# A change to a kernel

A Trainium2 kernel in Tile. Each change is traced through the code before it is run; then its result is given, and at the end why.

## The inputs

From the reference program:

~~~python
D_MODEL = 2048
BATCH = 1
SEQ = 256
DEPTH = 1
DEC_BATCH = 8
DEC_SEQ = 1
PAST_LEN = 2048
PAGE_SIZE = 128
SSD_HEADS = 32
SSD_HEAD_DIM = 64
SSD_WIDTH = SSD_HEADS * SSD_HEAD_DIM
SSD_STATE = 128
SSD_GROUPS = 4
SSD_HPG = SSD_HEADS // SSD_GROUPS
SSD_CONV = 4
SSD_CHUNK = 128
SSD_CONV_DIM = SSD_WIDTH + 2 * SSD_GROUPS * SSD_STATE
SC_WIDTH = 2048
SC_CONV = 3
PEER_HEADS = 8
PEER_KEYS = 128
PEER_EXPERTS = PEER_KEYS * PEER_KEYS
PEER_DKEY = 256
PEER_TOPK = 16
PEER_BLOCK = 128
PLE_DIM = 256
ALPHA = (2 * DEPTH) ** 0.25
BETA = (8 * DEPTH) ** -0.25
LN_EPS = 1e-5
RMS_EPS = 1e-5
IN_SPLITS = [SSD_WIDTH, SSD_CONV_DIM, SSD_HEADS, SC_WIDTH, SC_WIDTH, SC_WIDTH, D_MODEL, D_MODEL]
IN_COLS = sum(IN_SPLITS)
IN_OFFSETS = list(np.cumsum(IN_SPLITS)[:-1].tolist())
kernel_name = "hybrid_ssd_shortconv_peer_step"
~~~

The reference program's inputs, by name, type and shape:

~~~text
x_prompt: float32 [1, 256, 2048]
x_sample: float32 [8, 1, 2048]
p_prompt: float32 [1, 1, 256, 256]
p_sample: float32 [1, 8, 1, 256]
state_ssm: float32 [1, 8, 32, 64, 128]
state_ssd_conv: float32 [1, 8, 3, 3072]
state_shortconv: float32 [1, 8, 2, 2048]
w_in: float32 [1, 2048, 15392]
ssd_conv_w: float32 [1, 4, 3072]
ssd_conv_b: float32 [1, 3072]
ssd_dt_bias: float32 [1, 32]
ssd_a_log: float32 [1, 32]
ssd_d: float32 [1, 32]
ssd_norm_w: float32 [1, 2048]
sc_conv_w: float32 [1, 3, 2048]
w_branch_ssd: float32 [1, 2048, 2048]
w_branch_sc: float32 [1, 2048, 2048]
w_out: float32 [1, 2048, 2048]
ln1_g: float32 [1, 2048]
ln1_b: float32 [1, 2048]
peer_wq: float32 [1, 2048, 2048]
peer_keys1: float32 [1, 8, 128, 128]
peer_keys2: float32 [1, 8, 128, 128]
peer_u: float32 [1, 16384, 2048]
peer_v: float32 [1, 16384, 2048]
ln2_g: float32 [1, 2048]
ln2_b: float32 [1, 2048]
ple_gate_w: float32 [1, 2048, 2048]
ple_proj_w: float32 [1, 256, 2048]
~~~

## The kernel

This version passes the check below. Parts that the changes do not touch are left out, as marked.

~~~python
import math
from contextlib import ExitStack
import numpy as np
import concourse.bass as bass
import concourse.tile as tile
from concourse import mybir
from concourse._compat import with_exitstack
F = mybir.dt.float32
R = mybir.dt.float32r
U32 = mybir.dt.uint32
AF = mybir.ActivationFunctionType
OP = mybir.AluOpType
AX = mybir.AxisListType
D = 2048
PT = 256
NS = 8
T = PT + NS
TW = T + 2
NSP = 56
TD = T - NSP
KB = 16
HEADS = 32
GRP = 4
CH = 128
PADW = 3 + PT + 4 * NS
CONVW = PADW - 3
PH = 8
TOPK = 16
ALPHA = 2.0 ** 0.25
LN_EPS = 1e-5
RMS_EPS = 1e-5
NEG = -3.0e38
Z0, XS0, B0, C0, SB0, SC0, SH0, GA0, GB0 = 0, 16, 32, 36, 40, 56, 72, 88, 104
P_CW, P_CB, P_SW, P_D, P_NW, P_G1, P_B1, P_G2, P_B2, P_N = 0, 96, 120, 168, 184, 200, 216, 232, 248, 264
NE = 128
ECH = 8
STEP = 4
TB = 32
NB, TR = divmod(TD, TB)
U_ORDER = list(range(16, 125)) + list(range(16)) + list(range(125, 128))
DT_AT = list(range(KB - 2)) + [KB - 1, KB - 2]
GR = ((0, 32), (32, 16), (48, 8))
@with_exitstack
def hybrid_step(ctx: ExitStack, tc: tile.TileContext, xT, pT, w_in, w_dt, w_bs, w_bc, w_o, w_q, w_pg, w_pp,
                uT, vP, uR, vR, keysT, par, hpar, hist, h0, eye, tri, iota, fold, yT, o_hp, o_hs, o_cp, o_cs, o_sp, o_ss):
    nc = tc.nc
    te, ve, ac, gp, sy = nc.tensor, nc.vector, nc.scalar, nc.gpsimd, nc.sync
    cpool = ctx.enter_context(tc.tile_pool(name="cpool", bufs=1))
    wpool = ctx.enter_context(tc.tile_pool(name="wpool", bufs=1))
    blk_stack = ExitStack()
    ctx.push(blk_stack)
    blk = blk_stack.enter_context(tc.tile_pool(name="blk", bufs=1))
    dram = ctx.enter_context(tc.tile_pool(name="dram", bufs=1, space=bass.MemoryType.DRAM))
    psum = ctx.enter_context(tc.tile_pool(name="psum", bufs=1, space=bass.MemoryType.PSUM))
    bg_stack = ExitStack()
    ctx.push(bg_stack)
    BG = {"pool": bg_stack.enter_context(tc.tile_pool(name="bgp", bufs=1, space=bass.MemoryType.PSUM)), "n": 4}
    ctx.enter_context(tc.manual_schedule())
    NBLK = 13
    def block(name, dt=F, width=T):
        return blk.tile([128, width], dt, name=name, tag="b", bufs=NBLK)
    PR = {"left": []}
    def open_pairs(w):
        PR["stack"] = ExitStack()
        ctx.push(PR["stack"])
        PR["pool"] = PR["stack"].enter_context(tc.tile_pool(name="pairs" + str(w), bufs=1, side="right"))
        PR["w"], PR["left"] = w, []
    def pair(name):
        w = PR["w"]
        if not PR["left"]:
            t = quad(name)
            PR["left"] = [t[:, q * 2 * w:(q + 1) * 2 * w] for q in range(4)]
        return PR["left"].pop(0)
    def quad(name, dt=R):
        return PR["pool"].tile([128, 8 * PR["w"]], dt, name=name, tag="pr", bufs=KB // 4)
    open_pairs(T)
    class Blocks:
        def __init__(self, name, n, side=None, width=T):
            self.width = width
            self.stack = ExitStack()
            ctx.push(self.stack)
            self.pool = self.stack.enter_context(tc.tile_pool(name=name, bufs=1, side=side))
            self.name, self.n = name, n
        def __call__(self, name, dt=F, width=T):
            return self.pool.tile([128, self.width], dt, name=name, tag=self.name, bufs=self.n)[:, :width]
        def close(self):
            self.stack.close()
    def bank(name):
        return BG["pool"].tile([128, 512], F, name=name, tag="bg", bufs=BG["n"])
    cpar = cpool.tile([128, P_N], F, name="cpar")
    chp = cpool.tile([32, 2], F, name="chp")
    ident = cpool.tile([128, 128], F, name="ident")
    iot = cpool.tile([128, 128], F, name="iot")
    far = cpool.tile([128, TOPK], F, name="far")
    cst = cpool.tile([128, 2], F, name="cst")
    o2048 = cpool.tile([128, 128], F, name="o2048")
    o128 = cpool.tile([128, 128], F, name="o128")
    fld = cpool.tile([128, NSP], F, name="fld")
    x1sp = cpool.tile([128, KB, NSP], F, name="x1sp")
    sidx = cpool.tile([128, NSP], U32, name="sidx")
    scf = cpool.tile([128, NSP], F, name="scf")
    shid = cpool.tile([128, NSP], F, name="shid")
# ... lines 103 to 106 left out
    def col(base, j):
        return cpar[:, base + j:base + j + 1]
    order = []
    wt, his, los = {}, {}, {}
    st = {"dma": 0, "split": 0, "n": 3}
    NW = 3
    wfree = [wpool.tile([128, 2048], F, name=f"w{q}") for q in range(NW)]
    hifree = [wpool.tile([128, 1024], R, name=f"whi{q}") for q in range(4)]
    lofree = [wpool.tile([128, 1024], R, name=f"wlo{q}") for q in range(4)]
    def fetch(upto_i):
        while st["dma"] < min(upto_i + 1, 2 * len(order)) and (st["dma"] % 2 or wfree):
            i = st["dma"]
            if i % 2 == 0:
                st["w"] = wfree.pop(0)
            w, src = st["w"], order[i // 2]
            n = 1 if i < 4 else 2
            q = i % 2
            sy.dma_start(out=w[:, q * 1024:(q + n) * 1024], in_=src[:, q * 1024:(q + n) * 1024])
            for k in range(n):
                wt[i + k] = w[:, (q + k) * 1024:(q + k + 1) * 1024], w
            st["dma"] += n
    def split_w():
        while hifree and st["split"] < 2 * len(order):
            i = st["split"]
            fetch(i)
            w, whole = wt.pop(i)
            hi, lo = hifree.pop(0), lofree.pop(0)
            ac.copy(hi, w)
            ve.tensor_tensor(lo, w, hi.bitcast(F), OP.subtract)
            his[i], los[i] = hi, lo
            if i % 2:
                wfree.append(whole)
            st["split"] += 1
    tasks = []
    later = []
    clock = {"t": 0, "credit": 0.0, "in": False}
    def defer(n, fn):
        later.append((clock["t"] + n, fn))
    def soon(fn):
        defer(1 if clock["in"] else 2, fn)
    def tick(budget):
        clock["t"] += 1
        clock["in"] = True
        background(budget)
        clock["in"] = False
# ... lines 152 to 172 left out
    def spawn(gen, first=False):
        tk = {"gen": gen, "wait": 0}
        tasks.insert(0 if first else len(tasks), tk)
        return tk
    class Grid:
        def __init__(self):
            self.t = clock["t"]
        def __call__(self, n):
            self.t = max(self.t + n, clock["t"])
            return ("w", self.t - clock["t"])
    def run_out(tk):
        while tk in tasks:
            tick(1e9)
    def halves(ap):
        return ap.rearrange("p (a t) -> p a t", a=2)
    def even_odd(ap):
        return ap.rearrange("p (t a) -> p a t", a=2)
    def in_turn(ap):
        return ap.rearrange("p (a t) -> p t a", a=2)
    def split_later(src, name, new, hs, ls):
        h = new(name + "h", R)
        l = new(name + "l", R)
        hs.append(h)
        ls.append(l)
        def parts():
            ac.copy(halves(h), even_odd(src))
            ve.tensor_tensor(halves(l), even_odd(src), halves(h.bitcast(F)), OP.subtract)
        soon(parts)
        return h, l
    pos = {"i": 0}
    def half_mm(ps, i, kbs, xh, xl, first, last, m=128):
        hi, lo = his[i], los[i]
        n = len(kbs)
        if i < 2:
            for q0 in (0, 4):
                if i:
                    dt_mm(8 + q0, 12 + q0)
                for w, x in ((hi, xh), (hi, xl), (lo, xh)):
                    for q in range(q0, q0 + 4):
                        te.matmul(ps, w[:, q * 128:q * 128 + m], in_turn(x[kbs[q]]),
                                  start=(first and q == 0 and x is xh and w is hi), stop=(last and q == n - 1 and w is lo))
            return
        for q, kb in enumerate(kbs):
            wh, wl = hi[:, q * 128:q * 128 + m], lo[:, q * 128:q * 128 + m]
            vh, vl = in_turn(xh[kb]), in_turn(xl[kb])
            te.matmul(ps, wh, vh, start=(first and q == 0), stop=False)
            te.matmul(ps, wh, vl, start=False, stop=False)
            te.matmul(ps, wl, vh, start=False, stop=(last and q == n - 1))
    def next_half():
        i = pos["i"]
        pos["i"] += 1
        fetch(i + 2 * st["n"] - 1)
        split_w()
        return i
    def done_half(i):
        hifree.append(his.pop(i))
        lofree.append(los.pop(i))
    def col_block(xh, xl, evac, budget=1.3, width=T):
        ps = psum.tile([128, TW], F, name="mm", tag="mm", bufs=4)[:, :width]
        for half in range(2):
            i = next_half()
            half_mm(ps, i, range(half * 8, half * 8 + 8), xh, xl, half == 0, half == 1)
            done_half(i)
            if half == 1:
                evac(ps)
            tick(budget)
    def pair_block(xp, evac, budget, ps=None, first=True, last=True):
        if ps is None:
            ps = psum.tile([128, 512], F, name="mm", tag="mm", bufs=4)[:, :2 * TD]
        for half in range(2):
            i = next_half()
            hi, lo = his[i], los[i]
            for q in range(8):
                kb = half * 8 + q
                ws = slice(q * 128, q * 128 + 128)
                both = in_turn(xp[kb])
                one = xp[kb].rearrange("p (a o t) -> p o t a", a=2, o=2)[:, 0]
                if kb < KB - 1:
                    te.matmul(ps, hi[:, ws], both, start=(first and kb == 0), stop=False)
                te.matmul(ps[:, :TD], lo[:, ws], one, start=False, stop=False)
                if kb == KB - 1:
                    te.matmul(ps, hi[:, ws], both, start=False, stop=last)
            done_half(i)
            if half == 1 and last:
                evac(ps)
            tick(budget)
    def cols(w, c):
        order.append(w[c])
    xbc_order = list(range(16, 24)) + list(range(16))
    for b in xbc_order:
# ... lines 263 to 281 left out
    for c in range(ECH):
        for db in range(KB):
            cols(vP, c * KB + db)
    order.extend([w_pp[q] for q in range(2)])
    for j in range(16):
        cols(w_pg, j)
    xs_stack = ExitStack()
    ctx.push(xs_stack)
    xin = xs_stack.enter_context(tc.tile_pool(name="xin", bufs=1, side="right"))
    xq, x_h, x_l = [], [], []
    def load_x(q):
        xt = xin.tile([128, 4 * T], F, name=f"xin{q}")
        sy.dma_start(out=xt, in_=xT[:, 4 * q:4 * q + 4, :].rearrange("p b t -> p (b t)"))
        xq.append(xt)
    def split_x(q):
        t = quad("x").rearrange("p (q a t) -> p q a t", q=4, a=2)
        src = xq[q].rearrange("p (q t) -> p q t", q=4)
        for k in ((0, 1), (1, 4)) if q == 0 else ((0, 4),) if q == 1 else ((0, 2), (2, 4)):
            k = slice(*k)
            ac.copy(t[:, k, 0], src[:, k])
            ve.tensor_tensor(t[:, k, 1], src[:, k], t[:, k, 0].bitcast(F), OP.subtract)
        for k in range(4):
            x_h.append(t[:, k, 0])
            x_l.append(t[:, k, 1])
    wd_w = wfree.pop(0)
    wd = wd_w[:, 0:512]
    sy.dma_start(out=wd, in_=w_dt)
    load_x(0)
    load_x(1)
    fetch(1)
    load_x(2)
    load_x(3)
    fetch(3)
    ac.dma_start(out=chp, in_=hpar)
    ab = Blocks("ab", 48)
    early = ctx.enter_context(ExitStack())
    hp = early.enter_context(tc.tile_pool(name="hp", bufs=1))
    hst = hp.tile([128, 832], F, name="hst")
    tri01 = hp.tile([128, 128], F, name="tri01")
    for t, a in ((cpar, par), (hst, hist), (ident, eye), (tri01, tri), (iot, iota), (fld, fold)):
        sy.dma_start(out=t, in_=a)
    wdt = hifree.pop()
    wdp = wdt.rearrange("p (b a h) -> p b a h", b=KB, a=2)
    wdv = wd.rearrange("p (b h) -> p b h", b=KB)
    ac.copy(wdp[:, :, 0], wdv)
    ve.tensor_tensor(wdp[:, :, 1], wdv, wdp[:, :, 0].bitcast(F), OP.subtract)
    wfree.append(wd_w)
    split_x(0)
    split_x(1)
    keep = hifree.pop()
    split_w()
    hifree.append(keep)
    split_x(2)
    split_x(3)
    xs_stack.close()
    psd = psum.tile([128, TW], F, name="psd", tag="mm", bufs=4)
    def dt_mm(k0, k1):
        for k in range(k0, k1, 4):
            for q, x in enumerate((x_h, x_l)):
                for kb in range(k, k + 4):
                    at = DT_AT.index(kb) * 64
                    m = 128 if kb != DT_AT[-1] else 64
                    te.matmul(psd[:m, :T], wdt[:, at:at + m], in_turn(x[kb]),
                              start=(kb == 0 and q == 0), stop=(kb == KB - 1 and q == 1))
# ... lines 346 to 348 left out
    dt_mm(0, 8)
    ep = early.enter_context(tc.tile_pool(name="early", bufs=1))
    after = block("after", width=128)
    ones128 = block("ones", width=128)
    hst_c = hst[:, 0:576].rearrange("p (b s j) -> p b s j", b=24, s=NS)
    hst_s = hst[:, 576:832].rearrange("p (b s j) -> p b s j", b=16, s=NS)
    ncp = ep.tile([128, 24, 3], F, name="ncp")
    ncs = ep.tile([128, 24, NS, 3], F, name="ncs")
    nsp = ep.tile([128, 16, 2], F, name="nsp")
    nss = ep.tile([128, 16, NS, 2], F, name="nss")
    NPAD = 3
    pads = []
    for i in range(NPAD):
        pd = ep.tile([128, PADW], F, name=f"pad{i}")
        gp.memset(pd[:, 0:3], 0.0)
        pads.append(pd)
    gp.memset(ones128, 1.0)
    def pad_samples(pd, n=4):
        return pd[:, PADW - 4 * NS:].rearrange("p (s j) -> p s j", j=4)
    S = {}
    acs_d = dram.tile([HEADS, PT], F, name="acs_d")
    bc_d = dram.tile([2 * GRP * NS, 128], F, name="bc_d")
    half = ep.tile([32, 128], F, name="half")
    mine = ep.tile([32, 16], F, name="mine")
    two = ep.tile([32, 2], F, name="two")
    def dt_masks():
        heads = ident[:32, :32].rearrange("p (j a) -> p a j", a=2)
        gp.tensor_tensor(mine, heads[:, 0], heads[:, 1], OP.add)
        ve.tensor_reduce(two, heads, AX.X, OP.add)
        gp.tensor_copy(half.rearrange("p (a q) -> p a q", a=2), two[:, :, None].to_broadcast([32, 2, 64]))
    def dt_chain():
        gp.tensor_scalar(after, tri01, -1.0, 1.0, OP.mult, OP.add)
        gp.tensor_scalar(far, iot[:, 0:TOPK], 256.0, None, OP.mult)
        v = block("dtv")[:32, :T]
        ac.activation(v, psd[:32, :T], AF.Identity, bias=chp[:, 0:1])
        e = block("dte")[:32, :T]
        ac.copy(e, psd[32:64, :T])
        ve.tensor_tensor(v, v, e, OP.add)
        a = ep.tile([32, 1], F, name="acol")
# ... lines 388 to 395 left out
        t = block("dtt")[:32, :T]
# ... lines 397 to 413 left out
        ve.tensor_scalar(dta, dt, a, None, OP.mult)
        ones = na
        ve.memset(ones, 1.0)
        yield 1.2
        dt_masks()
        acs = block("acs")[:32, :PT]
        for c in range(2):
            sl = slice(c * CH, (c + 1) * CH)
            ve.tensor_tensor_scan(acs[:, sl], ones[:, sl], dta[:, sl], 0.0, OP.mult, OP.add)
        defer(3, lambda: sy.dma_start(out=acs_d, in_=acs))
        ds = ep.tile([32, 2, NS], F, name="ds")
        ve.tensor_copy(ds[:, 0, :], dt[:, PT:])
        yield 1.0
        yield ("w", 2)
        ps = bank("dtp")
        for q, src in enumerate((acs[:, :CH], acs[:, CH:], dt[:, :CH], dt[:, CH:PT], dta[:, :CH], dta[:, CH:PT])):
            te.transpose(ps[:, q * 32:(q + 1) * 32], src, ident[:32, :32])
        tcol = ep.tile([128, 7, 32], F, name="tcol")
        ac.copy(tcol[:, 0:6].rearrange("p q h -> p (q h)"), ps[:, 0:192])
        yield ("w", 2)
        pr = bank("dtr")
        te.matmul(pr[:, 0:32], after, tcol[:, 4], start=True, stop=True)
        te.matmul(pr[:, 32:64], after, tcol[:, 5], start=True, stop=True)
        te.matmul(pr[:, 64:96], ones128, tcol[:, 5], start=True, stop=True)
        yield ("w", 1)
        ac.activation(ds[:, 1, :], dta[:, PT:], AF.Exp)
        dec = block("dec", width=96).rearrange("p (q h) -> p q h", h=32)
        ac.activation(dec.rearrange("p q h -> p (q h)"), pr[:, 0:96], AF.Exp)
        ve.tensor_tensor(tcol[:, 5], dec[:, 0], tcol[:, 2], OP.mult)
        ve.tensor_tensor(tcol[:, 6], dec[:, 1], tcol[:, 3], OP.mult)
        ve.tensor_tensor(tcol[:, 4], tcol[:, 5], dec[:, 2], OP.mult)
        dsj = ep.tile([32, 16, 2, NS], F, name="dsj")
# ... lines 446 to 452 left out
        dexp = ep.tile([128, 16, 2, NS], F, name="dexp")
        ac.copy(dexp.rearrange("p j a s -> p (j a s)"), pe[:, 0:256])
        S["dexp"] = dexp
        yield 0.5
    padno = {"n": 0}
    BT, CT, XS = {}, {}, {}
    def conv_evac(b):
        def f(ps):
            pd = pads[padno["n"] % NPAD]
            padno["n"] += 1
            ac.copy(pd[:, 3:3 + PT], ps[:, :PT])
            sv = pad_samples(pd)
            gp.tensor_copy(sv[:, :, 0:3], hst_c[:, b])
            ac.copy(sv[:, :, 3], ps[:, PT:])
            acc = ep.tile([128, CONVW], F, name="cacc", tag="cacc", bufs=2)
            ac.activation(acc, pd[:, 0:CONVW], AF.Copy, scale=col(P_CW, b * 4))
            for j in range(1, 4):
                ve.scalar_tensor_tensor(acc, pd[:, j:j + CONVW], col(P_CW, b * 4 + j), acc, OP.mult, OP.add)
            gp.tensor_copy(ncp[:, b, :], pd[:, PT:PT + 3])
            gp.tensor_copy(ncs[:, b], sv[:, :, 1:4])
            o = ab("xs") if b < 16 else block("bc")
            def act():
                ac.activation(o[:, :PT], acc[:, :PT], AF.Silu, bias=col(P_CB, b))
                ac.activation(o[:, PT:], acc[:, PT + 3:PT + 3 + 4 * (NS - 1) + 1:4], AF.Silu, bias=col(P_CB, b))
                dst = XS if b < 16 else BT if b < 20 else CT
                dst[b if b < 16 else b % 4] = o
            soon(act)
        return f
    Y = {}
    ysum = ep.tile([128, 16, NS], F, name="ysum")
    hp_v = o_hp.rearrange("(b p) n -> p b n", p=128)
    def bc_rows():
        while len(BT) + len(CT) < 8:
            yield ("w", 1)
        both = ep.tile([128, 128], F, name="smp")
        gp.memset(both[:, 64:128], 0.0)
        smp = both[:, 0:64].rearrange("p (g s a) -> p g s a", g=GRP, a=2)
        for g in range(GRP):
            gp.tensor_copy(smp[:, g, :, 0], BT[g][:, PT:])
            gp.tensor_copy(smp[:, g, :, 1], CT[g][:, PT:])
        yield ("w", 2)
        ps = bank("bcr")
        te.transpose(ps[:, :128], both, ident)
        r = ep.tile([64, 128], F, name="bcs")
        ac.copy(r, ps[:64, :128])
        gp.dma_start(out=bc_d, in_=r)
        S["bc"] = 1
        yield 0.2
    def ssd_group(g):
        tcol = S["tcol"]
        hs = slice(8 * g, 8 * g + 8)
        ar = []
        for c in range(2):
            a = ep.tile([128, 8, CH], F, name="arow", tag="arow", bufs=3)
# ... lines 507 to 510 left out
        for c in range(2):
            sl = slice(c * CH, (c + 1) * CH)
            te.transpose(ps[:, sl], BT[g][:, sl], ident)
            te.matmul(ps[:, 256 + c * CH:256 + (c + 1) * CH], BT[g][:, sl], CT[g][:, sl], start=True, stop=True)
# ... lines 515 to 522 left out
        for c in range(2):
# ... lines 524 to 528 left out
            for nm, q in ((("xt", 2 + c), ("xf", 4), ("xp", 5)) if c == 0 else (("xt", 2 + c), ("xf", 6))):
                t = ep.tile([128, 512], F, name=nm, tag=nm, bufs=1 if nm == "xp" else 2)
# ... lines 531 to 539 left out
        ce = ep.tile([128, 8, CH], F, name="ce", tag="arow", bufs=3)
# ... lines 541 to 556 left out
        for q in range(4):
            sl = slice(q * 128, (q + 1) * 128)
            te.matmul(pf[:, sl], xf[0][:, sl], btok[:, 0], start=True, stop=False)
            te.matmul(pf[:, sl], xf[1][:, sl], btok[:, 1], start=False, stop=True)
# ... lines 561 to 571 left out
        py = [bank("g5") for _ in range(2)]
        for q in range(4):
            for a in range(2):
                hl = 2 * q + a
                ks = slice(hl * 64, hl * 64 + 64)
                o = py[q // 2][64 * a:64 * a + 64, (q % 2) * 256:(q % 2) * 256 + 256]
                te.matmul(o[:, :CH], xt[0][:, ks], ar[0][:, hl], start=True, stop=True)
# ... lines 579 to 588 left out
    def ssd_samples():
        while len(XS) < 4 or "dexp" not in S or "bc" not in S:
            yield ("w", 1)
        dexp = S["dexp"]
        xds, hts, bcs = {}, {}, {}
        units = [(g, s, a) for g in range(GRP) for s in range(NS) for a in range(2)]
        n = len(units)
        def rows(t, u):
            g, s, a = units[u]
            return t[s, 512 * g + 256 * a:512 * g + 256 * a + 256, :].rearrange("(q p) n -> p q n", p=128)
        u = 0
        while u < n + 5:
            if 0 <= u - 5:
                gp.dma_start(out=rows(o_hs, u - 5), in_=hts.pop(u - 5))
            if 0 <= u - 4 < n:
                v = u - 4
                g, s, a = units[v]
                for q in range(2):
                    jk = ab("jk", width=128)
                    ve.scalar_tensor_tensor(jk, hts[v][:, q], 1.0, bcs[v // 2][:, 1], OP.mult, OP.mult,
                                            accum_out=ysum[:, 4 * g + 2 * a + q, s:s + 1])
                if (s, a) == (NS - 1, 1):
                    for q in range(4):
                        j = 4 * g + q
                        ve.scalar_tensor_tensor(XS[j][:, PT:], XS[j][:, PT:], col(P_D, j), ysum[:, j], OP.mult, OP.add)
            if 0 <= u - 3 < n:
                v = u - 3
                g, s, a = units[v]
                for q in range(2):
                    ve.scalar_tensor_tensor(hts[v][:, q], bcs[v // 2][:, 0], xds[g][:, 2 * a + q, s:s + 1],
                                            hts[v][:, q], OP.mult, OP.add)
            if 0 <= u - 2 < n:
                v = u - 2
                g, s, a = units[v]
                for q in range(2):
                    ac.activation(hts[v][:, q], hts[v][:, q], AF.Copy, scale=dexp[:, 4 * g + 2 * a + q, 1, s:s + 1])
            if u < n:
                g, s, a = units[u]
                while 4 * g + 3 not in XS:
                    yield ("w", 1)
                if (s, a) == (0, 0):
                    xd = ep.tile([128, 4, NS], F, name="xd", tag="xd", bufs=2)
                    for q in range(4):
                        ve.tensor_tensor(xd[:, q], XS[4 * g + q][:, PT:], dexp[:, 4 * g + q, 0], OP.mult)
                    xds[g] = xd
                h = ep.tile([128, 2, 128], F, name="h0t", tag="h0t", bufs=8)
                sy.dma_start(out=h, in_=rows(h0, u))
                hts[u] = h
                if a == 0:
                    b = ab("bcb", width=256)
                    sy.dma_start(out=b, in_=bass.AP(tensor=bc_d.tensor, offset=bc_d.offset + (u // 2) * 256,
                                                    ap=[[0, 128], [1, 256]]))
                    bcs[u // 2] = b.rearrange("p (a n) -> p a n", a=2)
            u += 1
            yield 0.45
            yield ("w", 1 + u % 2)
    def ssd_all():
        for g in range(GRP):
            while len(XS) < 16 or "dexp" not in S:
                yield ("w", 1)
            yield from ssd_group(g)
    def dt_rest():
        hifree.append(wdt)
        spawn(dt_chain(), True)
    defer(2, dt_rest)
    for n, b in enumerate(xbc_order):
        col_block(x_h, x_l, conv_evac(b), 0.9)
# ... lines 656 to 662 left out
    SCB = {}
    def sc_c(j):
        def f(ps):
            t = block("scc")
            ac.copy(t, ps)
            SCB[j] = t
        return f
    def sc_h(j):
        def f(ps):
            pd = pads[padno["n"] % NPAD]
            padno["n"] += 1
            c = SCB.pop(j)
            ve.tensor_tensor(pd[:, 3:3 + PT], ps[:, :PT], c[:, :PT], OP.mult)
# ... lines 676 to 678 left out
            acc = ep.tile([128, CONVW], F, name="cacc", tag="cacc", bufs=2)
# ... lines 680 to 686 left out
    def sc_b(j):
        def f(ps):
            acc = SCB.pop(j)
            t = block("ybf")
            ve.tensor_tensor(t[:, :PT], ps[:, :PT], acc[:, :PT], OP.mult)
            ve.tensor_tensor(t[:, PT:], ps[:, PT:], acc[:, PT + 3:PT + 3 + 4 * (NS - 1) + 1:4], OP.mult)
            split_later(t, "yb", ab, yb_h, yb_l)
        return f
    for j in range(16):
        col_block(x_h, x_l, sc_c(j))
        col_block(x_h, x_l, sc_h(j))
        col_block(x_h, x_l, sc_b(j))
    gp.dma_start(out=o_sp, in_=nsp)
    gp.dma_start(out=o_ss, in_=nss)
# ... lines 701 to 706 left out
    def z_evac(j):
        def f(ps):
# ... lines 709 to 712 left out
            def square():
                s = block("ysq")
                ac.activation(s, Y[j], AF.Square)
                if j % 4 == 0:
                    sq[g] = s
                else:
                    ve.tensor_tensor(sq[g], sq[g], s, OP.add)
            soon(square)
        return f
    def rms():
# ... lines 723 to 739 left out
    for j in range(16):
        col_block(x_h, x_l, z_evac(j))
    rms_task = spawn(rms())
    SG, MB = {}, {}
    mx_h, mx_l = [], []
    def sig_evac(j):
        def f(ps):
            t = mblock("sg")
            ac.activation(t, ps, AF.Sigmoid)
            SG[j] = t
        return f
    def bc_evac(j):
        def f(ps):
            t = SG.pop(j)
            ve.tensor_tensor(t, ps, t, OP.mult)
            MB[j] = t
        return f
    def bs_evac(j):
        def f(ps):
            t = SG.pop(j)
            ve.tensor_tensor(t, ps, t, OP.mult)
            ve.tensor_tensor(t, t, MB.pop(j), OP.add)
            split_later(t, "mx", ab, mx_h, mx_l)
        return f
    for j in range(16):
        col_block(x_h, x_l, sig_evac(j))
        col_block(yb_h, yb_l, bc_evac(j))
    while tasks:
        tick(1.3)
    for j in range(16):
        col_block(x_h, x_l, sig_evac(j))
        col_block(ya_h, ya_l, bs_evac(j))
    mblock.close()
    class Norm:
        def __init__(self, g_base, b_base, name, new, block, w=T):
# ... lines 775 to 780 left out
            h = cpool.tile([128, 16, 2], R, name=name + "gbh")
            l = cpool.tile([128, 16, 2], R, name=name + "gbl")
            ac.copy(h, src)
            ve.tensor_tensor(l, src, h.bitcast(F), OP.subtract)
            self.gb = [h.bitcast(F), l.bitcast(F)]
            self.s0 = None
# ... lines 787 to 791 left out
        def pilot(self):
            ps = bank("pil")
            te.matmul(ps[:, :self.w], o128, self.s0[:, :self.w], start=True, stop=True)
            self.c = self.block("pc")
            ac.copy(self.c[:, :self.w], ps[:, :self.w])
            for s in self.first:
                self.gather(s)
        def gather(self, s):
            j = len(self.d)
            w = self.w
            beside = w < T
            ve.tensor_tensor(s[:, :w], s[:, :w], self.c[:, :w], OP.subtract)
            self.d.append(s[:, :T])
            h, l = self.new(self.name)
# ... lines 806 to 810 left out
            def on_act():
                ac.activation(hv, sv, AF.Copy, scale=col(self.g, j))
                ac.activation(q, s[:, :w], AF.Square)
                if j == 0:
                    if beside:
                        a = lp.tile([128, 2, w], F, name="da", tag="as", bufs=3)
# ... lines 817 to 823 left out
            def on_dve():
                ve.scalar_tensor_tensor(lv, sv, col(self.g, j), hv.bitcast(F), OP.mult, OP.subtract)
                if j and beside:
                    ve.tensor_tensor(self.both, self.both, s, OP.add)
                elif j:
                    for a, x in zip(self.acc[0], (s, q)):
                        ve.tensor_tensor(a, a, x, OP.add)
                self.n += 1
            self.h.append(h)
            self.l.append(l)
            for f in (on_act, on_dve):
                defer(4, f) if beside and j > 13 else soon(f)
        def rest(self, xs, sq):
            w, n = self.w, T - self.w
# ... lines 838 to 842 left out
            yield ("w", 1)
            ve.tensor_tensor(xs, xs, c[:, None, :].to_broadcast([128, 16, n]), OP.subtract)
            yield 1.0
            yield ("w", 1)
# ... lines 847 to 861 left out
                def low(h=h, l=l, x=x, j=j):
                    ve.scalar_tensor_tensor(l, x, col(self.g, j), h.bitcast(F), OP.mult, OP.subtract)
                soon(low)
                yield 0.2
        def add(self, s):
            if self.s0 is None:
                self.s0 = s
                defer(4, self.pilot)
            if self.c is None:
                self.first.append(s)
            else:
                self.gather(s)
# ... lines 874 to 896 left out
        def product(self, ps, now=False):
            sb = cpool.tile([128, 2], F, name="sgb", tag="sgb", bufs=4)
            ac.copy(sb, ps[:, T:TW])
            t = self.block("np")
            ve.scalar_tensor_tensor(t, self.m, ps[:, T:T + 1] if now else sb[:, 0:1], ps[:, :T], OP.mult, OP.subtract)
            ve.tensor_tensor(t, t, self.nr, OP.mult)
            return t, sb[:, 1:2]
        def normal(self, j, eng):
            d = self.d[j]
            eng.tensor_tensor(d, self.m, d, OP.subtract)
            eng.tensor_tensor(d, d, self.nr, OP.mult)
            soon(lambda: ac.activation(d, d, AF.Identity, bias=col(self.b, j), scale=col(self.g, j)))
            return d
        def parts(self, xp):
            for j in range(16):
# ... lines 912 to 915 left out
                xp.append(pr[:, 0:2 * TD])
                def split(d=d, h=h, l=l, j=j):
                    dv = even_odd(d[:, :TD])
                    ac.copy(h, dv)
                    ve.tensor_tensor(l, dv, h.bitcast(F), OP.subtract)
                    gp.tensor_copy(x1sp[:, j], d[:, TD:])
# ... lines 922 to 928 left out
    def xsum(h, l, j, new):
        t = new("xsum")
        ve.tensor_tensor(even_odd(t), halves(h[j].bitcast(F)), halves(l[j].bitcast(F)), OP.add)
        xf32[j] = t
    def wo_evac(j):
        def f(ps):
            t = xf32.pop(j)
            ve.scalar_tensor_tensor(t, t, ALPHA, ps, OP.mult, OP.add)
            n1.add(t)
        return f
# ... lines 939 to 942 left out
    def norm1():
        yield from n1.stats()
        yield from n1.parts(x1_p)
        DONE["x1"] = True
    spawn(norm1())
    keys_sb = {}
    Q = {}
    TT = ((PT // 2, 128, PH), (PT, 64, 1), (0, 128, PH))
# ... lines 951 to 954 left out
    t1 = t1_stack.enter_context(tc.tile_pool(name="topk1", bufs=1, side="right"))
    t2_stack = ExitStack()
    ctx.push(t2_stack)
    t2 = t2_stack.enter_context(tc.tile_pool(name="topk2", bufs=1, side="right"))
    TV = [[t1.tile([128, nh, TOPK], F, name=f"tv{t}{s}") for s in range(2)] for t, (_, _, nh) in enumerate(TT)]
    TI = [[t1.tile([128, nh, TOPK], U32, name=f"ti{t}{s}") for s in range(2)] for t, (_, _, nh) in enumerate(TT)]
    N1["block"] = lambda name: t2.tile([128, T], F, name=name, tag="b", bufs=NBLK)
    zq = t2.tile([128, 2 * PH * 64 + 64], F, name="zq")
    gp.memset(zq, 0.0)
    SC, P = {}, {}
    g_d = dram.tile([NB, 128, 128, TB], F, name="g_d")
    gr_d = dram.tile([128, 128, TR], F, name="gr_d")
    DONE = {}
    def load_keys(h):
        k = t2.tile([128, 2, 128], F, name="keys", tag="keys", bufs=2)
        gp.dma_start(out=k, in_=keysT[:, 2 * h:2 * h + 2, :])
        keys_sb[h] = k
    def q_evac(j):
        def f(ps):
            def late():
                t, sb = n1.product(ps)
                soon(lambda: ac.activation(t, t, AF.Identity, bias=sb))
                Q[j] = t
                if j % 2 == 1:
                    spawn(head_topk(j // 2))
            defer(3, late)
        return f
# ... lines 982 to 995 left out
    def head_topk(h):
# ... lines 997 to 1004 left out
        for t in (0, 2):
# ... lines 1006 to 1009 left out
            v = t2.tile([128, 2, 128], F, name="sv", tag="sv", bufs=3)
# ... lines 1011 to 1019 left out
        if h == PH - 1:
            v = t2.tile([128, 2, 128], F, name="sv", tag="sv", bufs=3)
            ac.copy(v[:64].rearrange("p s k -> p (s k)"), SC.pop("ps")[:64, 0:256])
            ps2[1] = v
        for t, v in sorted(ps2.items()):
            n = TT[t][1]
            hh = h if t != 1 else 0
            ws = [t2.tile([128, 128], F, name="sw", tag="sw", bufs=2) for s in range(2)]
# ... lines 1028 to 1031 left out
    def select(t, sel):
# ... lines 1033 to 1035 left out
        top = sp.tile([128, nh, TOPK], F, name="top", tag="top", bufs=1)
        pos_u = sp.tile([128, nh, TOPK], U32, name="posu", tag="posu", bufs=1)
        cand = sp.tile([128, nh, 112], F, name="cand", tag="cand", bufs=1)
# ... lines 1039 to 1050 left out
        ab_f = sp.tile([128, 4, w], F, name="abf", tag="abf", bufs=1)
        sh = [sp.tile([128, w], U32, name="sh", tag="sh", bufs=2) for _ in range(2)]
# ... lines 1053 to 1062 left out
        idf = [sp.tile([128, nh, TOPK], F, name="idf", tag="idf", bufs=2) for _ in range(2)]
# ... lines 1064 to 1068 left out
        HH = max(1, nh // 4)
        sh4 = [n, HH, TOPK, TOPK]
        todo = [(s, slice(h0_, h0_ + HH)) for s in range(2) for h0_ in range(0, nh, HH)]
        for k in range(0, len(todo), 2):
            bigs = []
            for s, hs in todo[k:k + 2]:
                af = ab_f[:, s].rearrange("p (h k) -> p h k", h=nh)
                big = sp.tile([128, HH, TOPK, TOPK], F, name="big", tag="big", bufs=2)
# ... lines 1077 to 1088 left out
        sm = sp.tile([128, nh], F, name="sm", tag="sm", bufs=2)
# ... lines 1090 to 1093 left out
    def select_all():
# ... lines 1095 to 1097 left out
        sp = P["sp"] = sp_stack.enter_context(tc.tile_pool(name="select", bufs=1))
        P["oh"] = oh_stack.enter_context(tc.tile_pool(name="onehot", bufs=1))
        for t, (t0, n, nh) in enumerate(TT):
            sel = sp.tile([128, 3, nh * TOPK], F, name=f"sel{t}")
# ... lines 1102 to 1119 left out
    sx_d = [dram.tile([128, n], U32, name=f"sx{g}_d") for g, (_, n) in enumerate(GR)]
    sg_d = [dram.tile([128, n], F, name=f"sg{g}_d") for g, (_, n) in enumerate(GR)]
    def send(sel, t, nh):
        sp = P["sp"]
        ix = sp.tile([128, nh * TOPK], U32, name=f"ix{t}")
        fx = sp.tile([128, nh * TOPK], F, name="fx", tag="fx", bufs=1)
# ... lines 1126 to 1128 left out
        for g, (k0, m) in enumerate(GR):
# ... lines 1130 to 1138 left out
    GS = {}
    def gates(t0, n):
        oh = P["oh"]
        grid = Grid()
        for tt in range(t0, t0 + n, 4):
            b0, q0 = divmod(tt, TB)
            tb = TB if b0 < NB else TR
            if q0 == 0:
                GS["t"] = oh.tile([128, 128, TB], F, name="gs", tag="gs", bufs=2)
            gs = GS["t"].rearrange("p e t -> p (e t)")[:, 0:128 * tb].rearrange("p (e t) -> p e t", t=tb)
            o1 = oh.tile([128, 4, 128], F, name="o1", tag="o1", bufs=3)
            o2 = oh.tile([128, 4, 128], F, name="o2", tag="o2", bufs=3)
# ... lines 1151 to 1162 left out
        DONE["G" + str(t0)] = True
    def g_mm(o1, o2, gs, q0):
        ps = bank("gps").rearrange("p (e t) -> p e t", t=4)
        for q in range(4):
            te.matmul(ps[:, :, q], o2[:, q], o1[:, q], start=True, stop=True)
        ac.copy(gs[:, :, q0:q0 + 4], ps)
    def sparse_experts():
        jobs = [(tab, k0, n, c) for k0, n in GR for tab in (uR, vR) for c in range(k0, k0 + n)]
        rows = {}
        def get(i):
            if i < len(jobs):
                tab, _, _, c = jobs[i]
                t = lp.tile([128, D], F, name="ug", tag="ug", bufs=2)
                gp.indirect_dma_start(out=t, out_offset=None, in_=tab,
                                      in_offset=bass.IndirectOffsetOnAxis(ap=sidx[:, c:c + 1], axis=0))
                rows[i] = t
        def index(g):
            k0, n = GR[g]
            gp.dma_start(out=sidx[:, k0:k0 + n], in_=sx_d[g])
            gp.dma_start(out=scf[:, k0:k0 + n], in_=sg_d[g])
        XR = {}
        def replicate(g):
            k0, n = GR[g]
            t = lp.tile([128, D], F, name="x1s", tag="x1s", bufs=2)
# ... lines 1187 to 1225 left out
        for i, (tab, k0, n, c) in enumerate(jobs):
# ... lines 1227 to 1261 left out
    lp = ctx.enter_context(tc.tile_pool(name="late", bufs=1))
    hifree.append(lp.tile([128, 1024], R, name="whi4"))
    lofree.append(lp.tile([128, 1024], R, name="wlo4"))
    wfree.append(lp.tile([128, 2048], F, name="w3"))
# ... lines 1266 to 1268 left out
    tp = tkp_stack.enter_context(tc.tile_pool(name="topk", bufs=1))
# ... lines 1270 to 1272 left out
    slot = [tp.tile([128, TD], F, name=f"slot{q}") for q in range(3)]
    spawn(select_all())
    a_d = dram.tile([NE // 4, 128, 4, TD], F, name="a_d")
    AS = {}
    AL0 = {}
    def u_near(e):
        def f(ps):
            if e % 4 == 0:
                AL0["t"] = (lp if e == 0 else vp).tile([128, 4, TD], F, name="al", tag="al", bufs=1 if e == 0 else 2)
# ... lines 1282 to 1285 left out
                def out():
                    p = t[:, e % 4 - 1:e % 4 + 1]
                    ac.activation(p, p, AF.Gelu)
                    if e % 4 == 3:
                        AL0[e // 4] = t
                defer(3, out)
        return f
    def u_evac(e):
        if e < 16:
            return u_near(e)
        def f(ps):
            if e % 2 == 0:
                AS["t"] = lp.tile([128, 2, TD], F, name="as", tag="as", bufs=3)
            t = AS["t"]
            ac.copy(t[:, e % 2], ps[:, TD:])
            ve.tensor_tensor(t[:, e % 2], ps[:, :TD], t[:, e % 2], OP.add)
            if e % 2:
                def out():
                    ac.activation(t, t, AF.Gelu)
                    ac.dma_start(out=a_d[e // 4, :, e % 4 - 1:e % 4 + 1], in_=t)
                defer(3, out)
        return f
    CO, ACC = {}, {}
    vp = None
    AL = {}
    def load(k):
        gl = vp.tile([128, 4 * TD], F, name="gl", tag="gl", bufs=2)
        m = gl[:, 0:4 * NB * TB].rearrange("p (b e t) -> p b e t", b=NB, e=4)
        r = gl[:, 4 * NB * TB:].rearrange("p (e t) -> p e t", e=4)
        gp.dma_start(out=m, in_=g_d[:, :, 4 * k:4 * k + 4, :].rearrange("b p e t -> p b e t"))
        gp.dma_start(out=r, in_=gr_d[:, 4 * k:4 * k + 4, :])
        al = None
        if k > 3:
            al = vp.tile([128, 4, TD], F, name="al", tag="al", bufs=2)
            gp.dma_start(out=al, in_=a_d[k])
        AL[k] = (al, m, r)
    def prep(c):
        if c < 2:
            yield ("w", 7 - c)
        for k in range(4 * c, 4 * c + 4):
# ... lines 1326 to 1341 left out
            else:
                co = vp.tile([128, 8 * TD], R, name="co", tag="co", bufs=4)
# ... lines 1344 to 1352 left out
    def r2_pair(name):
        if not R2["left"]:
            n = R2["n"]
            tag, bufs, m = ("co", 4, 3) if n < 4 else ("gl", 2, 1) if n < 6 else ("al", 2, 1)
            t = vp.tile([128, (8 if m == 3 else 4) * TD], R, name=name, tag=tag, bufs=bufs)
            R2["n"] += 1
            R2["left"] = [t[:, q * 2 * TW:(q + 1) * 2 * TW] for q in range(m)]
        pr = R2["left"].pop(0)
        return pr[:, 0:TW], pr[:, TW:2 * TW]
    R2 = {"left": [], "n": 0}
    LB = {"left": [], "mean": []}
    def late_block(name):
        if name in ("m", "m2"):
            if not LB["mean"]:
                t = lp.tile([128, 4 * TD], F, name="mean", tag="al", bufs=1)
                LB["mean"] = [t[:, q * T:(q + 1) * T] for q in range(2)]
            return LB["mean"].pop(0)
        if not LB["left"]:
            t = lp.tile([128, D], F, name="lb", tag="x1s", bufs=2)
            LB["left"] = [t[:, q * T:(q + 1) * T] for q in range(7)]
        return LB["left"].pop(0)
    n2 = Norm(P_G2, P_B2, "r2", r2_pair, late_block, TD)
    def v_evac(c, db):
        def f(ps):
            a = ACC[db]
            if c == 0 or db in KEPT:
                ve.scalar_tensor_tensor(a, a, ALPHA, ps, OP.mult, OP.add)
            else:
                ve.tensor_tensor(a, ps, a, OP.add)
            if c == ECH - 1:
                ve.tensor_tensor(a[:, :TD], a[:, :TD], a[:, TD:], OP.add)
                n2.add(a)
        return f
    def finish():
        while "sparse" not in DONE or n2.acc is None:
            yield ("w", 1)
        spawn(ple_parts())
        sq = lp.tile([128, D], F, name="sq", tag="ug", bufs=2)[:, 0:KB * NSP].rearrange("p (j t) -> p j t", t=NSP)
        yield from n2.rest(x1sp, sq)
        DONE["rest"] = True
    def residual():
        yield ("w", 8)
        for db in range(KB):
            t = vp.tile([128, 2 * TD], F, name="acc", tag="acc", bufs=KB)
            ac.copy(t.rearrange("p (o t a) -> p o a t", o=2, a=2),
                    x1_p[db].bitcast(F).rearrange("p (a o t) -> p o a t", a=2, o=2))
            ACC[db] = t
            if db % 2:
                yield ("w", 1)
    def ple_parts():
        pi = lp.tile([128, D], F, name="pi", tag="ug", bufs=2)[:, 0:2 * T].rearrange("p (q t) -> p q t", q=2)
        gp.dma_start(out=pi, in_=pT)
        pp = lp.tile([128, D], R, name="pp", tag="x1s", bufs=2)[:, 0:4 * T].rearrange("p (a q t) -> p a q t", q=2, a=2)
        yield ("w", 4)
        ac.copy(pp[:, 0], pi)
        ve.tensor_tensor(pp[:, 1], pi, pp[:, 0].bitcast(F), OP.subtract)
        for q in range(2):
            p_h.append(pp[:, 0, q])
            p_l.append(pp[:, 1, q])
        yield 0.7
    def to_v():
        nonlocal vp
        oh_stack.close()
        sp_stack.close()
        tkp_stack.close()
        t1_stack.close()
        vp = ctx.enter_context(tc.tile_pool(name="vp", bufs=1))
        t = spawn(prep(0), True)
        spawn(residual(), True)
        return t
# ... lines 1423 to 1434 left out
    PJ = {}
    bg_stack.close()
    BG["n"] = 2
    BG["pool"] = ctx.enter_context(tc.tile_pool(name="bgv", bufs=1, space=bass.MemoryType.PSUM))
    KEPT = {db: BG["pool"].tile([128, 512], F, name="kept" + str(db))[:, :2 * TD] for db in (5, 12)}
    for c in range(ECH):
# ... lines 1441 to 1446 left out
        for db in range(KB):
            if db in KEPT:
                pair_block(co, v_evac(c, db), 1.1, KEPT[db], c == 0, c == ECH - 1)
            else:
                pair_block(co, v_evac(c, db), 1.1)
    def ple_mm(ps, hi, lo, c):
        for kb in range(2):
            sl = slice((c * 2 + kb) * 128, (c * 2 + kb) * 128 + 128)
            vh, vl = in_turn(p_h[kb]), in_turn(p_l[kb])
            te.matmul(ps, hi[:, sl], vh, start=(kb == 0), stop=False)
            te.matmul(ps, hi[:, sl], vl, start=False, stop=False)
            te.matmul(ps, lo[:, sl], vh, start=False, stop=(kb == 1))
    def ple_half(q):
        i = next_half()
        hi, lo = his[i], los[i]
        for c in range(4 if q < 3 else 3):
            if (q, c) in ((0, 1), (0, 2), (1, 1), (1, 2)):
                ps = BG["pool"].tile([128, 512], F, name="kept" + str(5 if c == 1 else 12))[:, :T]
            elif q == 0 and c == 3 or q == 1 and c in (0, 3):
                ps = bank("ple")[:, :T]
            else:
                ps = psum.tile([128, TW], F, name="mm", tag="mm", bufs=4)[:, :T]
# ... lines 1469 to 1479 left out
    def norm2():
        while len(n2.d) < 16 or "rest" not in DONE:
            yield ("w", 1)
        yield ("w", 1)
        yield from n2.stats()
        DONE["n2"] = True
        for j in range(16):
            n2.normal(j, ve)
            yield ("w", 1)
# ... lines 1489 to 1497 left out
                def sig():
                    ac.activation(t, t, AF.Sigmoid, bias=sb)
                    ve.tensor_tensor(t, t, PJ.pop(j), OP.mult)
                    ve.tensor_tensor(t, t, n2.d[j], OP.add)
                    (gp if j < 15 else sy).dma_start(out=yT[j * 128:(j + 1) * 128, :], in_=t)
# ... lines 1503 to 1510 left out
            def ready():
                if "n2" in DONE:
                    late()
                else:
                    defer(1, ready)
# ... lines 1516 to 1522 left out
def _pack(w):
    c = w.shape[1] // 128
    return w.reshape(16, 128, c, 128).transpose(2, 1, 0, 3).reshape(c, 128, 2048)
def _cols(v, n):
    return v.reshape(n, 128).T
def _inputs(x_prompt, x_sample, p_prompt, p_sample, state_ssm, state_ssd_conv, state_shortconv,
# ... lines 1529 to 1547 left out
    return dict(
# ... lines 1549 to 1563 left out
        iota=np.tile(np.arange(128, dtype=np.float32), (128, 1)),
        fold=np.concatenate([np.repeat(np.eye(n), 128 // n, 0) for _, n in GR[:-1]]
                            + [np.tile(np.repeat(np.eye(NS), TOPK // NS, 0), (PH, 1))], 1).astype(np.float32),
    )
_OUTS = dict(yT=(D, T), o_hp=(2048, 128), o_hs=(NS, 2048, 128), o_cp=(128, 24, 3), o_cs=(128, 24, NS, 3),
             o_sp=(128, 16, 2), o_ss=(128, 16, NS, 2))
def _outputs(r):
    y = r["yT"].T
    return (y[None, :PT], y[PT:, None],
            r["o_hp"].reshape(1, 1, 32, 64, 128),
            r["o_cp"].transpose(2, 1, 0).reshape(1, 1, 3, 3072),
            r["o_sp"].transpose(2, 1, 0).reshape(1, 1, 2, 2048),
            r["o_hs"].reshape(1, NS, 32, 64, 128),
            r["o_cs"].transpose(2, 3, 1, 0).reshape(1, NS, 3, 3072),
            r["o_ss"].transpose(2, 3, 1, 0).reshape(1, NS, 2, 2048))
def kernel(**inputs):
# ... lines 1580 to 1584 left out
    for name, a in ins.items():
        arrays[name] = np.ascontiguousarray(a)
        aps[name] = nc.dram_tensor(name, a.shape, mybir.dt.from_np(a.dtype), kind="ExternalInput").ap()
    for name, shape in _OUTS.items():
        aps[name] = nc.dram_tensor(name, shape, F, kind="ExternalOutput").ap()
# ... lines 1590 to 1594 left out
~~~

## The check

Each version is built for the chip and then run in the instruction-level simulator with its race detector on. The run must end, and the outputs must be finite and agree with the reference within bounds. A version can fail by a data race, a semaphore race, a deadlock, NaN or inf, wrong values, a read of memory that it has not written, or a refusal by the build. The simulator fills memory that was never written with NaN and refuses most reads of bytes that still belong to an earlier tile. Tile gives a tile its slot at its first write; tiles of one tag take their slots in the order in which the code first writes them, while other ready work may be reordered; a deadlock over slots is found when the kernel is built. The race detector takes semaphore waits and drains, with what follows from them, as order. Queue order serves between TensorE's matmuls and transposes, except in the row-tile case below; on another engine it does not order a compute instruction's write after an earlier compute instruction's read, whatever the distance. It also counts as data races, when nothing orders them, two engines on one PSUM bank and 32-partition quadrant, reads included; two matmuls from different row tiles of one tiling mode into one bank and quadrant; and two Pool instructions in which different Q7 cores both read or both write the same 16 partitions, the cores being counted from each operand's start partition. A wait on an engine's compute instruction covers its earlier compute instructions. Most reads of SBUF or PSUM bytes last written under another tensor's name are refused, padding included.

## Change 1, to the kernel above

~~~diff
--- before.py
+++ after.py
@@ -205,9 +205,9 @@
         n = len(kbs)
         if i < 2:
             for q0 in (0, 4):
-                if i:
-                    dt_mm(8 + q0, 12 + q0)
                 for w, x in ((hi, xh), (hi, xl), (lo, xh)):
+                    if w is hi:
+                        dt_mm(kbs[q0], x)
                     for q in range(q0, q0 + 4):
                         te.matmul(ps, w[:, q * 128:q * 128 + m], in_turn(x[kbs[q]]),
                                   start=(first and q == 0 and x is xh and w is hi), stop=(last and q == n - 1 and w is lo))
@@ -296,7 +296,7 @@
     def split_x(q):
         t = quad("x").rearrange("p (q a t) -> p q a t", q=4, a=2)
         src = xq[q].rearrange("p (q t) -> p q t", q=4)
-        for k in ((0, 1), (1, 4)) if q == 0 else ((0, 4),) if q == 1 else ((0, 2), (2, 4)):
+        for k in ((0, 1), (1, 4)) if q == 0 else ((0, 2), (2, 4)):
             k = slice(*k)
             ac.copy(t[:, k, 0], src[:, k])
             ve.tensor_tensor(t[:, k, 1], src[:, k], t[:, k, 0].bitcast(F), OP.subtract)
@@ -306,11 +306,11 @@
     wd_w = wfree.pop(0)
     wd = wd_w[:, 0:512]
     sy.dma_start(out=wd, in_=w_dt)
-    load_x(0)
-    load_x(1)
-    fetch(1)
-    load_x(2)
-    load_x(3)
+    w0 = wfree.pop(0)
+    for q in range(4):
+        load_x(q)
+        sy.dma_start(out=w0[:, q * 512:(q + 1) * 512], in_=order[0][:, q * 512:(q + 1) * 512])
+    st["dma"] = st["split"] = 2
     fetch(3)
     ac.dma_start(out=chp, in_=hpar)
     ab = Blocks("ab", 48)
@@ -326,30 +326,29 @@
     ac.copy(wdp[:, :, 0], wdv)
     ve.tensor_tensor(wdp[:, :, 1], wdv, wdp[:, :, 0].bitcast(F), OP.subtract)
     wfree.append(wd_w)
-    split_x(0)
-    split_x(1)
-    keep = hifree.pop()
-    split_w()
-    hifree.append(keep)
-    split_x(2)
-    split_x(3)
+    for i in range(2):
+        his[i], los[i] = hifree.pop(0), lofree.pop(0)
+    for q in range(4):
+        split_x(q)
+        s = slice(q % 2 * 512, q % 2 * 512 + 512)
+        hi, lo, w = his[q // 2][:, s], los[q // 2][:, s], w0[:, q * 512:(q + 1) * 512]
+        ac.copy(hi, w)
+        ve.tensor_tensor(lo, w, hi.bitcast(F), OP.subtract)
+    wfree.append(w0)
     xs_stack.close()
     psd = psum.tile([128, TW], F, name="psd", tag="mm", bufs=4)
-    def dt_mm(k0, k1):
-        for k in range(k0, k1, 4):
-            for q, x in enumerate((x_h, x_l)):
-                for kb in range(k, k + 4):
-                    at = DT_AT.index(kb) * 64
-                    m = 128 if kb != DT_AT[-1] else 64
-                    te.matmul(psd[:m, :T], wdt[:, at:at + m], in_turn(x[kb]),
-                              start=(kb == 0 and q == 0), stop=(kb == KB - 1 and q == 1))
+    def dt_mm(k, x):
+        for kb in range(k, k + 4):
+            at = DT_AT.index(kb) * 64
+            m = 128 if kb != DT_AT[-1] else 64
+            te.matmul(psd[:m, :T], wdt[:, at:at + m], in_turn(x[kb]),
+                      start=(kb == 0 and x is x_h), stop=(kb == KB - 1 and x is x_l))
     wps = bank("warm")
     for q in range(14):
         te.matmul(wps[:, 0:128], o2048, o2048, start=True, stop=True)
-    dt_mm(0, 8)
     ep = early.enter_context(tc.tile_pool(name="early", bufs=1))
-    after = block("after", width=128)
-    ones128 = block("ones", width=128)
+    after = ep.tile([128, 128], F, name="after")
+    ones128 = ep.tile([128, 128], F, name="ones")
     hst_c = hst[:, 0:576].rearrange("p (b s j) -> p b s j", b=24, s=NS)
     hst_s = hst[:, 576:832].rearrange("p (b s j) -> p b s j", b=16, s=NS)
     ncp = ep.tile([128, 24, 3], F, name="ncp")
@@ -393,6 +392,7 @@
         yield 0.6
         yield ("w", 1)
         ac.activation(e, na, AF.Exp)
+        yield ("w", 1)
         t = block("dtt")[:32, :T]
         ve.tensor_scalar(t, e, 2.0, None, OP.add)
         ve.reciprocal(t, t)
@@ -476,7 +476,7 @@
                 ac.activation(o[:, PT:], acc[:, PT + 3:PT + 3 + 4 * (NS - 1) + 1:4], AF.Silu, bias=col(P_CB, b))
                 dst = XS if b < 16 else BT if b < 20 else CT
                 dst[b if b < 16 else b % 4] = o
-            soon(act)
+            defer(4 if padno["n"] == 1 else 2, act)
         return f
     Y = {}
     ysum = ep.tile([128, 16, NS], F, name="ysum")
@@ -652,7 +652,7 @@
         spawn(dt_chain(), True)
     defer(2, dt_rest)
     for n, b in enumerate(xbc_order):
-        col_block(x_h, x_l, conv_evac(b), 0.9)
+        col_block(x_h, x_l, conv_evac(b), 0.9 if n > 11 else 0.6)
         if n == 7:
             spawn(bc_rows())
             smp_task = spawn(ssd_samples())
~~~

### Trace

1. The hunks in order.
 - `half_mm`: `dt_mm` moves inside the `(w, x)` loop for i = 0 and 1, with new arguments. It touches PSUM tag "mm" (`psd`, `ps`).
 - `split_x`: q = 1 now splits in two pieces.
 - Loads: `w0` is taken by hand from `wfree`. Its four 512-column pieces alternate with `load_x`, and `st["dma"] = st["split"] = 2`.
 - Splits: `his[0..1]` and `los[0..1]` are filled in four pieces between the `split_x` calls.
 - `dt_mm(k, x)`: four matmuls per call; the early `dt_mm(0, 8)` is gone.
 - `after` and `ones128` move from `blk` tag "b" to pool `early`.
 - `dt_chain`: one more `yield ("w", 1)` before `dtt`.
 - `conv_evac`: the first `act` is deferred by 4, the others by 2.
 - Budget is 0.6 for n ≤ 11, otherwise 0.9.

2. Does every `dt_mm` product still appear exactly once? `kbs` is `range(half * 8, half * 8 + 8)`. For i = 0, `kbs[0]` = 0 and `kbs[4]` = 4; for i = 1 they are 8 and 12. `w is hi` holds for (hi, xh) and (hi, xl) and fails for (lo, xh), because `lo` is another tile. So the calls are (0,xh), (0,xl), (4,xh), (4,xl), then 8 and 12 likewise: 16 blocks times two parts, 32 matmuls. The old pair loops also gave 32.

3. Are the flags right? `x is x_h` compares list objects, and `col_block(x_h, x_l, conv_evac(b), ...)` passes those very lists. `start` is true only at kb = 0 with `x_h`, the first matmul into `psd`, at position 0 with m = 128, so all four quadrants are cleared. `stop` falls at kb = 15 with `x_l`. In the last call kb = 14 sits at position 15 (at = 960, m = 64, columns 960 to 1023), while kb = 15 sits at position 14 (at = 896, m = 128, columns to 1023). Both stay inside the 1024 columns of `wdt`, and kb = 15 is last, so the stop is on the final matmul.

4. `psd` and `ps` are now two open accumulation groups, interleaved. Can one `first_mm` clear the other's bits? The Trainium skill's PSUM page says a start clears one 2 KiB bank on the written quadrants. They are separate tiles, and PSUM tiles are padded to a bank. `psd` starts at kb = 0, and `ps` starts next in its own bank. No bits are shared.

5. Slot order of tag "mm": `psd` is called before `ps` but has no write until the first `half_mm`. There `dt_mm(kbs[q0], x)` precedes the `ps` matmuls, so `psd` is written first and `ps` second. Four slots exist. `dt_rest` is deferred by 2 from t = 0, so it is due at tick 2, after the second half has emitted its last `dt_mm`. The readers of `psd` then come through `dt_chain` as before, and `wdt` returns to `hifree` only after its last matmul has been emitted.

6. The ring of weight tiles. `wfree` is [w0,w1,w2]; `wd_w` takes tile w0 and the variable `w0` takes tile w1. With `st["dma"]` = 2, `fetch(3)` enters at i = 2, takes w2, loads `order[1][:, 0:1024]`, then i = 3 loads the other 1024. dma = 4. Before, `fetch(1)` and `fetch(3)` left the same state. After the splits `wfree` = [w0 tile, w1 tile], the same as before.

7. Are `wt[0]` and `wt[1]` missed? `split_w` pops `wt` from `st["split"]` = 2 on, so neither is asked for. `hifree` after `wdt = hifree.pop()` is [whi0, whi1, whi2]; two go to `his`, leaving [whi2]. Old code held `keep` aside and ended with [whi2] too. `lofree` is [wlo2, wlo3] both ways.

8. Values of the pieces. q = 0: `his[0][:, 0:512]` from `w0[:, 0:512]`, blocks 0–3. q = 1: `his[0][:, 512:1024]` from columns 512–1023. q = 2: `his[1][:, 0:512]` from 1024–1535. q = 3: the last 512. All 2048 columns are covered once, and each low part subtracts its own high slice. Each piece was loaded into `w0` by a DMA with the same column range, so every byte has a writer under that name.

9. `split_x(1)` with slices (0,2) and (2,4) covers k = 0..3, as (0,4) did. `x_h` and `x_l` still receive four entries per call. `xs_stack.close()` still follows all four splits.

10. Do the new outer names `w`, `s`, `hi`, `lo`, `i` reach a closure? The printed nested functions bind these as parameters or locals (`half_mm`, `split_w`, `pair`, `rows`). None printed reads an outer one.

11. `after` and `ones128`: `gp.memset(ones128, 1.0)` writes one and `gp.tensor_scalar(after, ...)` writes the other before the `dtr` matmuls read them. Both are float32 [128,128], legal for Pool in SBUF and for TensorE. Their pool is `early`, opened before both uses.

12. Space: `early` grows by 1024 bytes. Printed tiles at that time: pairs 33792, wpool 57344, blk 13728, ab 50688, hp 3840, cpool about 8200, and `early` about 45600 before growth, near 213200. That sum already passes 208 KiB (212992) for the passing code, with lines 515–588 still partly unseen. So the usable limit here is not that number, or a term is not simultaneous. The total cannot be formed from the printed lines; it remains an open risk of 1 KiB.

13. Tag "b" has 13 slots. `after` and `ones` no longer hold two until `dtr`. The added wait in `dt_chain` lengthens the life of `v`, `e` and `na` by one tick, which can overlap at most about one more "bc" block. Two freed against one gained leaves no new pressure. The remainder of `dt_chain` is partly left out.

14. The deferral of the first `act` against tag "cacc", bufs = 2. Is the third `acc` written before `act` 0 is emitted? Ticks: b0 gives 1, 2; b1 gives 3, 4; b2 gives 5, 6. Block 0's `f` runs at t = 1 with `padno["n"]` already 1, so it is due at 5. Block 1 runs at t = 3 and is due at 5. Block 2's `f` runs at t = 5, after tick 5's background and before tick 6. So act 0 is emitted before the third `acc`, provided `background` runs entries whose time has come; its body is left out. A delay of 6 would have crossed; 4 does not.

15. Other blocks: `soon` outside a tick is `defer(2, ...)`, and `evac(ps)` is called outside a tick, so 2 is unchanged. "bc" tiles get slots at `act`, and act 0 is queued before act 1, keeping order. `pads` has 3; block 3 reuses pad 0, whose readers are emitted directly in `f`, not in `act`.

16. Budget 0.6 for the first 12 blocks. Up to n = 11 the tasks include `dt_chain`, `bc_rows` and a waiting `ssd_samples`, which needs four XS (n = 11). 24 ticks of 0.6 give 14.4 credit, while the printed yields of `dt_chain` and `bc_rows` total only a few units. Consumers test `"dexp" not in S` and `"bc" not in S`, so lateness delays them rather than reading early. Lines 656–662 and 701–706 are left out.

17. Weighing: flags, coverage, slot order and weight-ring counts all come out equal to the old state. The riskiest new access is the interleaved `psd` group, closed by its own bank and by `start=(kb == 0 and x is x_h)`. What remains is 1 KiB in `early` and the unseen due test in `background`, neither shown to fail. The forecast is a pass.

Verdict before the run: it passes the check (chance of passing: 79 in 100).

### Result

The version passed the check. It also gave the right result on a Trainium2 chip.

## Why change 1 passed

A near version deadlocked:

~~~text
DeadlockException: Deadlock detected!
Tile bc_807 (needed by I-837, InstActivation from kernel.py::475) is waiting for a slot of tag 'b' of pool 'blk' (bufs=13); all of that tag's slots are held by after_188, bc_304, bc_384, bc_457, bc_524, bc_594, bc_665, bc_736, dte_309, dtn_315, dtt_417, dtv_307, ones_189.
If the tiles on a line above must be live at the same time, raise bufs= for their tag or give some of them another tag.
  line 1590, in kernel: with tile.TileContext(nc) as tc:
~~~

From that version to this one:

~~~diff
--- before.py
+++ after.py
@@ -348,6 +348,6 @@
         te.matmul(wps[:, 0:128], o2048, o2048, start=True, stop=True)
     ep = early.enter_context(tc.tile_pool(name="early", bufs=1))
-    after = block("after", width=128)
-    ones128 = block("ones", width=128)
+    after = ep.tile([128, 128], F, name="after")
+    ones128 = ep.tile([128, 128], F, name="ones")
     hst_c = hst[:, 0:576].rearrange("p (b s j) -> p b s j", b=24, s=NS)
     hst_s = hst[:, 576:832].rearrange("p (b s j) -> p b s j", b=16, s=NS)
~~~

The tightest place is tag "b" of pool `blk`, whose size is set by `NBLK = 13`. The near version's message lists thirteen holders: seven bc tiles, `dtv`, `dte`, `dtn`, `dtt`, `after` and `ones`. The activation that first writes the eighth bc tile, bc_807, found no slot.

`xbc_order` begins with `range(16, 24)`, so eight bc tiles come early, while `dt_chain` is still running. The chain now has an added `yield ("w", 1)`, and the budget is `0.9 if n > 11 else 0.6`. Likely the instructions that would release the dt tiles, `after` and `ones` are emitted after the blocked activation, so no slot can come free. The chain is partly left out.

`after` and `ones128` must live until the `dtr` matmuls. The only differing lines, `after = ep.tile(...)` and `ones128 = ep.tile(...)`, move them to pool `early`. At the same point, with the same other holders, eleven slots would be held and bc_807 would be the twelfth.

The rule comes from the message: tiles live at once must fit their tag's `bufs`. The old kernel also kept both tiles in "b"; likely its faster chain freed slots in time.

The trace in hindsight. The forecast was right. Step 13 met the deciding place: `after` and `ones` "no longer hold two until `dtr`". It offset two freed slots against one gained, but did not count the thirteen holders, and step 17 named the interleaved `psd` group as riskiest instead. The near run shows that tag "b" was the critical place.



Step 12's printed terms do total about 213,200 bytes, above 212,992. The build accepted 1,024 more, which settles the space doubt for this build. Steps 13 and 16 rested partly on left-out lines of `dt_chain`, and step 14 on `background`; the pass settles their doubts for this version.

To carry over. When a change delays a task that shares a pool tag with a stream of other tiles, list every tile of that tag that is live when the stream's last early tile is first written, and compare the total with `bufs`, counting long-lived constants among the holders.
